# Gated backbone block with linear attention, spatial gating and convolutional feed-forward

A Trainium2 kernel in Tile, and a series of changes to it. Each change is traced through the code, then its result is given.

The kernel runs one 512-token backbone block. Weights pass through `specs` and `loads`: a DMA fills a `raw` tile, ScalarE copies it into an F32R high part `wh`, VectorE writes the remainder `wl`, and TensorE adds three partial products per block in PSUM. `weights(lead, ahead)` splits and loads a fixed distance in front of the matmuls, and `strassen` computes its large products from seven block products. Activations live in the slots of tags "h" and "l" and constants in `cp`; tracked tile accesses generate the semaphores, and a few manual edges fix instruction order.

## The inputs

The reference program's inputs, by name, type and shape:

~~~text
x: float32 [1, 512, 1024]
c: float32 [1, 1024]
ctx: float32 [1, 256, 1024]
c_ctx: float32 [1024]
w_ada: float32 [1, 1024, 6144]
b_ada: float32 [1, 6144]
norm1_g: float32 [1, 1024]
norm2_g: float32 [1, 1024]
w_in: float32 [1, 1024, 7200]
sgu_ln_g: float32 [1, 1024]
sgu_ln_b: float32 [1, 1024]
sgu_w: float32 [1, 8, 128, 128]
sgu_b: float32 [1, 8, 128]
gla_w2: float32 [1, 2, 16, 512]
gla_b2: float32 [1, 2, 512]
gla_norm_g: float32 [1, 1024]
w_br_a: float32 [1, 1024, 1024]
w_br_b: float32 [1, 1024, 1024]
w_o: float32 [1, 1024, 1024]
ffn_w_up: float32 [1, 1024, 5632]
ffn_conv_w: float32 [1, 3, 3, 2816]
ffn_conv_b: float32 [1, 2816]
ffn_w_down: float32 [1, 2816, 1024]
final_norm_g: float32 [1024]
~~~

## The kernel

This version passes the check below. Parts that the changes do not touch are left out, as marked.

~~~python
from contextlib import ExitStack
import concourse.bass as bass
import concourse.tile as tile
from concourse import mybir
from concourse.masks import make_identity
from concourse._compat import with_exitstack
F32 = mybir.dt.float32
F32R = mybir.dt.float32r
BF16 = mybir.dt.bfloat16
U32 = mybir.dt.uint32
AF = mybir.ActivationFunctionType
ALU = mybir.AluOpType
AX = mybir.AxisListType
P = 128
D = 1024
S = 512
LC = 256
KT = 8
NH = 4
FF = 2816
FT = 22
GW = 64
EPS = 1e-6
O_U, O_VS, O_Q, O_R, O_GA, O_GB, O_K, O_V, O_LR = 0, 1024, 2048, 2560, 3584, 4608, 5632, 6144, 7168
HEAP = 44
LATE = 27
AHEAD = 3
@with_exitstack
def backbone_kernel(
    stack: ExitStack,
    tc: tile.TileContext,
    x, c, ctx, c_ctx, w_ada, b_ada, norm1_g, norm2_g, w_in, sgu_ln_g, sgu_ln_b, sgu_w, sgu_b,
    gla_w2, gla_b2, gla_norm_g, w_br_a, w_br_b, w_o, ffn_w_up, ffn_conv_w, ffn_conv_b,
    ffn_w_down, final_norm_g, out,
):
    nc = tc.nc
    V, A, G, T = nc.vector, nc.scalar, nc.gpsimd, nc.tensor
    cp = stack.enter_context(tc.tile_pool(name="cp", bufs=1))
    wp = stack.enter_context(tc.tile_pool(name="wp", bufs=5))
    hp = stack.enter_context(tc.tile_pool(name="hp", bufs=HEAP))
    lp = stack.enter_context(tc.tile_pool(name="lp", bufs=LATE))
    sp = stack.enter_context(tc.tile_pool(name="sp", bufs=8))
    pm = stack.enter_context(tc.tile_pool(name="pm", bufs=4, space=bass.MemoryType.PSUM))
    pg = stack.enter_context(tc.tile_pool(name="pg", bufs=4, space=bass.MemoryType.PSUM))
    cnt = [0]
    def nm(s):
        cnt[0] += 1
        return f"{s}_{cnt[0]}"
    def heap(shape, dt=F32, s="h"):
        return hp.tile(shape, dt, tag="h", name=nm(s))
    def late(shape, dt=F32, s="l"):
        return lp.tile(shape, dt, tag="l", name=nm(s))
    def small(n, s="s"):
        return sp.tile([P, n], F32, tag=f"sm{n}", name=nm(s))
    def mm():
        return pm.tile([P, 512], F32, tag="mm", name=nm("mm"))
    def gl():
        return pg.tile([P, 512], F32, tag="gl", name=nm("gl"))
    def const(shape, s, dt=F32):
        return cp.tile(shape, dt, tag=s, name=s)
    dma = nc.sync.dma_start
    def traced():
        return nc.cur_bb.bb.instructions
    def in_order(start, *engines):
        last = {}
        for i in traced()[start:]:
            e = i.engine
            if e in engines:
                if e in last:
                    tc.add_manual_dep(i, last[e], mybir.DependencyInfo(
                        mybir.DependencyClass.NoSync, mybir.DependencyReason.DATA), reason="in_order")
                last[e] = i.name
    def behind(start, name):
        for i in traced()[start:]:
            tc.add_manual_dep(i, name, mybir.DependencyInfo(
                mybir.DependencyClass.NoSync, mybir.DependencyReason.DATA), reason="behind")
    def table_for(func):
        name = [i.name for i in traced() if i.engine == nc.scalar.engine][-1]
        start = len(traced())
        A.preload_act_table(func)
        behind(start, name)
    ident = const([P, P], "ident")
    make_identity(nc, ident)
    ones = const([P, P], "ones")
    G.memset(ones, 1.0)
    maskf = const([P, P], "maskf")
    G.affine_select(out=maskf, in_=ones, pattern=[[1, P]], base=0, channel_multiplier=-1,
                    compare_op=ALU.is_ge, fill=0.0)
    maskb = const([P, P], "maskb")
    G.affine_select(out=maskb, in_=ones, pattern=[[-1, P]], base=0, channel_multiplier=1,
                    compare_op=ALU.is_ge, fill=0.0)
    eps_t = const([P, 1], "eps_t")
    G.memset(eps_t, EPS)
    one_t = const([P, 1], "one_t")
    G.memset(one_t, 1.0)
    masks = (maskf.bitcast(U32), maskb.bitcast(U32))
    r8 = lambda ap: ap.rearrange("(a p) -> a p", p=P)
    adma = nc.scalar.dma_start
    A.preload_act_table_set("natural_log_exp_and_others")
    rows_a = late([72, P], s="rows")
    for o, ap in ((0, c[0]), (8, c_ctx), (16, norm1_g[0]), (24, b_ada[0])):
        adma(rows_a[o:o + ap.shape[0] // P, :], r8(ap))
    def tok_load(ap, n, pool):
        tiles = []
        for t in range(n):
            pair = [pool([P, 512], s="xin") for _ in range(2)]
            for hf in range(2):
                dma(pair[hf], ap[t * P:(t + 1) * P, hf * 512:(hf + 1) * 512])
            tiles.append(pair)
        return tiles
    START = len(traced())
    xin = tok_load(x[0], 4, heap)
    specs, loads, last_load = [], [], {}
    def raw_tile(kn, n):
        return wp.tile([P, kn, n], F32, tag="raw", name=nm("raw"), bufs=4)
    def split_new(raw, kn, n):
        wh = wp.tile([P, kn, n], F32R, tag="wh", name=nm("wh"))
        wl = wp.tile([P, kn, n], F32R, tag="wl", name=nm("wl"))
        A.copy(wh, raw)
        V.tensor_tensor(wl, raw, wh.bitcast(F32), op=ALU.subtract)
        return wh, wl
    def w_cols(w, c0, n=P, k0=0, kn=KT, scaled=False):
        ap = w[k0 * P:(k0 + kn) * P, c0:c0 + n].rearrange("(k p) c -> p k c", p=P)
        held = []
        def load():
            held.append(raw_tile(kn, n))
            dma(held[0], ap)
            last_load["cols"] = traced()[-1].name
        def split():
            if not scaled:
                return split_new(held.pop(), kn, n)
            raw = held.pop()
            wh = wp.tile([P, kn, n], F32R, tag="wh", name=nm("wh"))
            wl = wp.tile([P, kn, n], F32R, tag="wl", name=nm("wl"))
            for kk in range(kn):
                g_ = gng[:, k0 + kk:k0 + kk + 1]
                A.mul(wh[:, kk, :], raw[:, kk, :], g_)
                V.scalar_tensor_tensor(wl[:, kk, :], raw[:, kk, :], g_, wh[:, kk, :].bitcast(F32), op0=ALU.mult,
                                       op1=ALU.subtract)
            return wh, wl
        loads.append((len(specs), load))
        specs.append(split)
    def w_wide(w, scaled=False):
        for hf in range(2):
            for k in range(KT // 2):
                w_cols(w, hf * 512, 512, 2 * k, 2, scaled)
    def w_strassen(w, c0, add_b12=False, low_first=False):
        base = len(specs)
        blk = lambda kh, nh, j: w[(4 * kh + 2 * j) * P:(4 * kh + 2 * j + 2) * P, c0 + nh * 512:c0 + nh * 512 + 512]
        raws = {}
        tt = [None, None]
        def load_raw(name, kh, nh, j):
            def load():
                raws[name, j] = raw_tile(2, 512)
                dma(raws[name, j], blk(kh, nh, j).rearrange("(k p) c -> p k c", p=P))
                last_load[name] = traced()[-1].name
            return load
        def add_rows(j, kh, nh):
            for kk in range(2):
                G.dma_start(tt[j][kk], blk(kh, nh, j)[kk * P:(kk + 1) * P, :], accum_op=ALU.add)
        def load_b12(j):
            def load():
                load_raw("b12", 0, 1, j)()
                if add_b12:
                    G.dma_start(raws["b12", j], blk(0, 0, j).rearrange("(k p) c -> p k c", p=P), accum_op=ALU.add)
            return load
        def load_t(j):
            def load():
                tt[j] = [(late if low_first else heap)([P, 512], s="tt") for _ in range(2)]
                start = len(traced())
                for kk in range(2):
                    dma(tt[j][kk], blk(1, 1, j)[kk * P:(kk + 1) * P, :])
                if low_first:
                    behind(start, last_load["cols"])
                add_rows(j, 0, 1)
            return load
        def split_t(j):
            wh = wp.tile([P, 2, 512], F32R, tag="wh", name=nm("wh"))
            wl = wp.tile([P, 2, 512], F32R, tag="wl", name=nm("wl"))
            for kk in range(2):
                A.copy(wh[:, kk, :], tt[j][kk])
                V.tensor_tensor(wl[:, kk, :], tt[j][kk], wh[:, kk, :].bitcast(F32), op=ALU.subtract)
            return wh, wl
        def split_raw(name, j):
            return lambda: split_new(raws.pop((name, j)), 2, 512)
        def split_t2(j):
            def split():
                r11, r12 = raws.pop(("b11k", j)), raws["b12", j]
                if not add_b12:
                    V.tensor_tensor(r12, r12, r11, op=ALU.add)
                for kk in range(2):
                    V.tensor_tensor(tt[j][kk], tt[j][kk], r11[:, kk, :], op=ALU.add)
                w = split_t(j)
                add_rows(j, 1, 0)
                return w
            return split
        def split_b11(j):
            def split():
                raws["b11k", j] = raws["b11", j]
                return split_new(raws.pop(("b11", j)), 2, 512)
            return split
        js = range(2)
        b21, t1 = [split_raw("b21", j) for j in js], [split_raw("b12", j) for j in js]
        t4 = [lambda j=j: split_t(j) for j in js]
        specs.extend([split_b11(j) for j in js] + [(lambda j=j: split_t(j)) for j in js] + [split_t2(j) for j in js] +
                     (t1 + t4 + b21 if low_first else b21 + t1 + t4) + [split_raw("b22", j) for j in js])
        for o, fs in ((0, [load_raw("b11", 0, 0, j) for j in js]), (2, [load_t(j) for j in js]),
                      (4, [load_b12(j) for j in js]),
                      (10 if low_first else 6, [load_raw("b21", 1, 0, j) for j in js]),
                      (12 if low_first else 10, [load_raw("b22", 1, 1, j) for j in js])):
            loads.extend((base + o + j, fs[j]) for j in js)
    wi = w_in[0]
    for h in range(1, NH):
        if h > 1:
            w_cols(wi, O_V + h * 256, 256, 0, 4)
            w_cols(wi, O_V + h * 256, 256, 4, 4)
        for hh in ((1, 2), (3,), ())[h - 1]:
# ... lines 218 to 234 left out
    pos = [0, 0, 0]
    def stream_load(upto):
        while pos[0] < len(loads) and loads[pos[0]][0] < upto:
            loads[pos[0]][1]()
            pos[0] += 1
    def stream_split(upto):
        while pos[1] < min(upto, len(specs)):
            i = pos[1]
            stream_load(i + 1)
            splits[i] = specs[i]()
            pos[1] += 1
    def weights(lead=1, ahead=AHEAD):
        i = pos[2]
        pos[2] += 1
        stream_split(i + 1 + lead)
        stream_load(i + 1 + ahead)
        return splits.pop(i)
    GROUPS = (1, 1, 1, 1, 2, 2)
    NG = len(GROUPS)
    G0 = [sum(GROUPS[:i]) for i in range(NG)]
    fv = [tuple(wp.tile([P, 2, 512], dt, tag=tag, name=nm(tag), **kw)
                for tag, dt, kw in (("raw", F32, dict(bufs=4)), ("wh", F32R, {}), ("wl", F32R, {})))
          for _ in range(4)]
    fqk = []
    w_lr = late([P, KT, 32], s="w_lr")
    adma(w_lr, wi[:, O_LR:O_LR + 32].rearrange("(k p) c -> p k c", p=P))
    def ada_load(g):
        wa = []
        cg = GROUPS[g] * P
        nk = 512 // cg
        for kp in range(KT // nk):
            for kind in range(2):
                t_ = (heap if g in (3, 4) else late)([P, nk, cg], s="wa")
                c0 = kind * D + G0[g] * P
# ... lines 269 to 271 left out
    def first_load(i):
        rows = lambda c0, n: wi[2 * i * P:(2 * i + 2) * P, c0:c0 + n].rearrange("(k p) c -> p k c", p=P)
        dma(fv[i][0], rows(O_V, 512))
        raw = heap([P, 2, 2, P], s="qkraw")
# ... lines 276 to 302 left out
    def tick(n=1):
        for _ in range(n):
            while bg:
# ... lines 306 to 308 left out
                except StopIteration:
                    bg.pop(0)
    def drain():
        while bg:
            tick()
    def split_act(src, n=512, s="a", lo_pool=heap, hi_pool=heap, eng=None):
        hi = hi_pool([P, n], F32R, s=s + "h")
        lo = lo_pool([P, n], F32R, s=s + "l")
        (eng or V.tensor_copy)(hi, src)
        V.tensor_tensor(lo, src, hi.bitcast(F32), op=ALU.subtract)
        return hi, lo
    def prod_k(ps, w, acts, k, c0, n):
        wh, wl = w
        ah, al = acts[k]
        for i, (a, b) in enumerate(((wh, ah), (wh, al), (wl, ah))):
            T.matmul(ps, a[:, k, :], b[:, c0:c0 + n], start=(k == 0 and i == 0), stop=(k == KT - 1 and i == 2))
    def prod_cm(ps, w, acts, c0=0, n=512):
        for k in range(KT):
            prod_k(ps, w, acts, k, c0, n)
    def prods_cm(pss, ws, acts, c0, n, then=None):
        for k in range(KT):
            ah, al = acts[k]
            steps = [(u, z) for u in range(len(ws)) for z in range(3)]
            if k == 0:
                steps.sort(key=lambda uz: uz[1])
            for u, z in steps:
                wh, wl = ws[u]
# ... lines 336 to 346 left out
    def wide_step(ps, w, acts, t, k):
        wh, wl = w
        ah, al = acts(k, t)
        for i, (a, b) in enumerate(((ah, wh), (ah, wl), (al, wh))):
            T.matmul(ps, a, b[:, k % 2, :], start=(k == 0 and i == 0), stop=(k == KT - 1 and i == 2))
    def of_cols(acts):
        return lambda k, t: [z[:, t * P:(t + 1) * P] for z in acts[k]]
    def of_blocks(acts):
        return lambda k, t: [z[:, (k % 4) * P:(k % 4 + 1) * P] for z in acts[t, k // 4]]
# ... lines 356 to 376 left out
    def wide_kk(acts, done, step):
        wide_half(0, [mm() for _ in range(4)], acts, done, step, 2)
        wide_half(1, [gl() for _ in range(4)], acts, done, step, 2, 6)
    def strassen(acts, done, step, low_first=False):
        def prod(ps, name, again):
            for j in range(2):
                wh, wl = weights(3, 6)
                for t in range(2):
                    for kk in range(2):
                        ah, al = acts(name, 2 * j + kk, t)
                        first = j == 0 and kk == 0 and not again
                        for i, (a, b) in enumerate(((ah, wh), (ah, wl), (al, wh))):
                            T.matmul(ps[t], a, b[:, kk, :], start=(first and i == 0),
                                     stop=(j == 1 and kk == 1 and i == 2), skip_group_check=again)
                step()
        pair = lambda pool: [pool() for _ in range(2)]
        a = pair(mm)
        prod(a, "a11", False)
        b = pair(gl)
        for t in range(2):
            A.copy(b[t], a[t])
        e = pair(mm)
        prod(e, "s3", False)
        es = [heap([P, 512], s="es") for _ in range(2)]
        for t in range(2):
            A.copy(es[t], e[t])
        prod(b, "s2", True)
        c = pair(gl)
        for t in range(2):
            A.copy(c[t], b[t])
            V.tensor_tensor(b[t], b[t], es[t], op=ALU.add)
        def c11():
            prod(a, "a12", True)
            for t in range(2):
                done(0, t, a[t], 1.0)
        if not low_first:
            c11()
        prod(c, "s1", True)
        for t in range(2):
            V.tensor_tensor(es[t], c[t], es[t], op=ALU.add)
            done(1, 2 + t, es[t], -1.0)
        prod(b, "a22", True)
        for t in range(2):
            done(0, 2 + t, b[t], 1.0)
        if low_first:
            c11()
        prod(c, "s4", True)
        for t in range(2):
            done(1, t, c[t], -1.0)
    def rstd_of(ss, n, dim):
        r = small(n, "rstd")
        A.activation(r, ss, AF.Sqrt, bias=eps_t, scale=1.0 / dim)
        V.reciprocal(r, r)
        return r
    def columns(rows, n, name, bank=mm):
        ps = bank()
        T.transpose(ps[:, :n], rows, ident[:n, :n])
        cols_ = const([P, n], name)
        V.tensor_copy(cols_, ps[:, :n])
        return cols_
    vec_a = columns(rows_a, 72, "vec_a")
    cT, n1g, bada = vec_a[:, 0:16], vec_a[:, 16:24], vec_a[:, 24:72]
    sg = small(16, "sg")
    A.activation(sg, cT, AF.Exp, scale=-1.0)
    V.tensor_scalar(sg, sg, 1.0, None, op0=ALU.add)
    V.reciprocal(sg, sg)
    cs = const([P, KT, 32], "cs")
    V.memset(cs, 0.0)
    V.tensor_tensor(cs[:, :, 0], cT[:, 0:8], sg[:, 0:8], op=ALU.mult)
    V.tensor_tensor(cs[:, :, 1], cT[:, 8:16], sg[:, 8:16], op=ALU.mult)
    selm = const([P, 4], "selm")
    for i in range(4):
        V.tensor_tensor(selm[:, i:i + 1], ident[:, 32 * (i // 2) + i % 2:32 * (i // 2) + i % 2 + 1],
                        ident[:, 64 + 32 * (i // 2) + i % 2:64 + 32 * (i // 2) + i % 2 + 1], op=ALU.add)
    bsc1 = const([P, 8], "bsc1")
    V.tensor_scalar(bsc1, bada[:, 8:16], 1.0, None, op0=ALU.add)
    sel96 = const([P, 3, 32], "sel96")
    V.tensor_tensor(sel96[:, 0, :], ident[:, 0:32], ident[:, 32:64], op=ALU.add)
    for i in (64, 96):
        V.tensor_tensor(sel96[:, 0, :], sel96[:, 0, :], ident[:, i:i + 32], op=ALU.add)
    V.tensor_copy(sel96[:, 1:3, :], sel96[:, 0:1, :].to_broadcast([P, 2, 32]))
    def norm_sq(pair, hf, ss):
        junk = heap([P, 512], BF16, s="junk")
        A.activation(junk, pair[hf], AF.Square, accum_out=ss[:, hf:hf + 1])
# ... lines 461 to 467 left out
    def rstd_b(v, r):
        t_ = small(1, "t")
        V.tensor_tensor(t_, r, r, op=ALU.mult)
        V.scalar_tensor_tensor(t_, t_, -0.5, v, op0=ALU.mult, op1=ALU.mult)
        V.scalar_tensor_tensor(r, t_, 1.5, r, op0=ALU.add, op1=ALU.mult)
    def norm_scale(pair, r, split=False):
        V.tensor_scalar(pair[0], pair[0], r, None, op0=ALU.mult)
        if split:
            A.mul(pair[1], pair[1], r)
        else:
            V.tensor_scalar(pair[1], pair[1], r, None, op0=ALU.mult)
    def norm_tiles(tiles, then):
        n = len(tiles)
        ss = [small(2, "ss") for _ in range(n)]
        todo = [(t, hf) for t in range(n) for hf in range(2)]
        sq = lambda: norm_sq(tiles[todo[0][0]], todo[0][1], ss[todo.pop(0)[0]]) if todo else None
        vr = [None] * n
        sq()
# ... lines 486 to 495 left out
    STRICT = len(traced())
    xps = [(mm, gl)[k < 1 or k > 4]() for k in range(KT - 1)]
    def x_turn(ps, t, k):
        T.transpose(ps[:, t * P:(t + 1) * P], xin[t][k // 4][:, (k % 4) * P:(k % 4 + 1) * P], ident)
    fx = [heap([P, S], s="xT") for _ in range(KT)]
    def x_out(k, ps, eng):
        eng(fx[k], ps)
# ... lines 503 to 509 left out
    for i in range(10):
        T.matmul(xps[1][:, :256], ones, ident.unsqueeze(1).to_broadcast([P, 2, P]), start=True, stop=True)
    am, bm_ = const([P, KT, 2], "am"), const([P, KT, 2], "bm")
    def first_high(i):
        for raw, wh, _ in (fqk[i], fv[i]):
            A.copy(wh, raw)
    def first_low(i):
        for raw, wh, wl in (fqk[i], fv[i]):
            V.tensor_tensor(wl, raw, wh.bitcast(F32), op=ALU.subtract)
    hx, hc, fc = [], [], []
    def ada_dot(g):
        cg = GROUPS[g] * P
        wa = was.pop(g)
        nk = 512 // cg
        aps = gl()
        for k in range(KT):
            for kind in range(2):
                j = kind + 2 * (k % 2)
                T.matmul(aps[32 * j:32 * j + 32, :cg], cs[:, k, :], wa[2 * (k // nk) + kind][:, k % nk, :],
                         start=(k < 2), stop=(k >= KT - 2), tile_position=(0, 32 * j))
        return [heap([P, cg], s="asb"), aps[:, :cg]]
# ... lines 531 to 573 left out
    def lr_stack(dst, ps):
        V.tensor_copy(dst, ps)
        V.tensor_tensor(dst[64:96, :], ps[64:96, :], dst[64:96, :].bitcast(F32), op=ALU.subtract)
    def lr_part(ps, f, k0):
        for k in range(k0, k0 + 4):
            j = 32 * (k % 4)
            T.matmul(ps[j:j + 32, :], w_lr[:, k, :], f[k], start=(k < 4), stop=(k >= 4), tile_position=(0, j))
    def lr_out(dst, sb, n):
        ps = gl()
        T.matmul(ps[:96, :n], sel96.rearrange("p a b -> p (a b)"), sb, start=True, stop=True)
        lr_stack(dst, ps[:96, :n])
    QS = float(P) ** -0.5
# ... lines 586 to 611 left out
    def split_ps(hi, lo, ps):
        A.copy(hi, ps)
        V.tensor_tensor(lo, ps, hi.bitcast(F32), op=ALU.subtract)
    heads = [dict() for _ in range(NH)]
    o_tok = []
    def v_tiles(h):
        heads[h]["vx"] = [[late([P, 2, 256], F32R, s="vx") for _ in range(2)] for _ in range(2)]
        heads[h]["vc"] = [late([P, 2, 256], F32R, s="vc") for _ in range(2)]
# ... lines 620 to 643 left out
    AT = {0: 1, 1: 0, 2: 1, 3: 1, 4: 0}
    for k in range(KT):
# ... lines 646 to 649 left out
        if k == 6:
            norm_tiles(cin, lambda t: None)
            stream_split(1)
        if k == KT - 1:
# ... lines 654 to 681 left out
        if k % 4 == 3:
            lr_part(lrp, fx, k - 3)
    k1 = splits.pop(0)
    pos[2] = 1
    kps = gl()
# ... lines 687 to 699 left out
    for d in range(2):
        t_ = late([P, 4, P], s="pmask")
        G.memset(t_, 0.0)
        pmask.append(t_)
    lrc = heap([96, LC], F32R, s="lrc")
    oss = const([P, NH, 4], "oss")
    def gate_col(h):
        return ([b2[:, d * 4 + h:d * 4 + h + 1] for d in range(2)],
                [w2s[d][:, h * P:(h + 1) * P] for d in range(2)])
    def step_zc(h):
        zc_head(h)
        zc_tail(h)
    def zc_head(h):
        S_ = heads[h]
        bcol, wz = gate_col(h)
        zc = gl()
        for d in range(2):
            T.matmul(zc[:, d * LC:(d + 1) * LC], wz[d], lrc, start=True, stop=True)
        l = heap([P, 2, LC], s="lc")
        m = heap([P, 2, LC], s="mc")
        for d in range(2):
            A.activation(l[:, d, :], zc[:, d * LC:(d + 1) * LC], AF.Abs, bias=bcol[d])
        for d in range(2):
            V.tensor_scalar(m[:, d, :], zc[:, d * LC:(d + 1) * LC], bcol[d], 0.0, op0=ALU.add, op1=ALU.min)
        S_["zc"] = l, m
    def zc_tail(h):
        S_ = heads[h]
        l, m = S_.pop("zc")
        A.activation(l, l, AF.Exp, scale=-1.0)
        A.activation(l, l, AF.Ln, bias=one_t)
        for d in range(2):
            r = slice(None, None, -1 if d == 0 else 1)
            V.tensor_tensor_scan(m[:, d, r], m[:, d, r], l[:, d, r], 0.0, op0=ALU.add, op1=ALU.subtract)
            G.memset(l[:, d, LC - 1:LC] if d == 0 else l[:, d, 0:1], 1.0)
            A.activation(l[:, d, d:LC - 1 + d], m[:, d, 1 - d:LC - d], AF.Exp, scale=1.0 / 16)
        S_["ec"] = l
    def step_zx(h):
        zx_head(h)
        zx_tail(h)
    def zx_head(h):
        S_ = heads[h]
# ... lines 741 to 755 left out
    def zx_tail(h):
        S_ = heads[h]
        lx, mx = S_.pop("zx")
        for t_ in lx:
            A.activation(t_, t_, AF.Exp, scale=-1.0)
# ... lines 761 to 785 left out
    def step_decay(h):
        S_ = heads[h]
        kx, qx, kc = kxs.pop(h), qxs.pop(h), kcs.pop(h)
        v4 = lambda ap: ap.rearrange("p (i t) -> p i t", i=4)
        S_["q"], S_["k"] = [], []
        for d in range(2):
# ... lines 792 to 794 left out
            S_["q"].append(S_["eq"][d])
        V.tensor_tensor(S_["ec"], S_["ec"], kc.unsqueeze(1).to_broadcast([P, 2, LC]), op=ALU.mult)
    def mm3(ps, a, b, start, stop):
        for z, (p_, q_) in enumerate(((a[0], b[0]), (a[0], b[1]), (a[1], b[0]))):
            T.matmul(ps, p_, q_, start=(start and z == 0), stop=(stop and z == 2))
# ... lines 800 to 805 left out
    def step_transpose(h):
        S_ = heads[h]
# ... lines 808 to 823 left out
    def step_scores(h):
        S_ = heads[h]
# ... lines 826 to 835 left out
    def split_st(pair, raw):
        A.copy(pair[0], raw)
        V.tensor_tensor(pair[1], raw, pair[0].bitcast(F32), op=ALU.subtract)
    def step_s0(h):
        S_ = heads[h]
# ... lines 841 to 853 left out
    def step_u(h, n0, n1):
        S_ = heads[h]
# ... lines 856 to 866 left out
    def step_o(h, part):
        S_ = heads[h]
# ... lines 869 to 881 left out
    def hook():
        if hooks:
            f = hooks.pop(0)
            f[0](*f[1:])
# ... lines 886 to 896 left out
    def o_tiles(h):
        heads[h]["o"] = [late([P, 2, 256], s="o") for _ in range(2)]
        o_tok.append(heads[h]["o"])
# ... lines 900 to 926 left out
    for t in range(2):
# ... lines 928 to 935 left out
        if t == 0:
            lrp = gl()
            for k0 in (0, 4):
                lr_part(lrp[:, :LC], fc, k0)
            lsc = heap([P, LC], s="lsc")
            A.copy(lsc, lrp[:, :LC])
            lr_out(lrc, lsc, LC)
            step_zc(0)
    ctx_k(0, lambda k: [z[:, 1, k % 2, :] for z in fqk[k // 2][1:]])
    step_decay(0)
    o_tiles(0)
    ctx_k(1, lambda k: [z[:, k, :] for z in k1])
    hooks += steps(0)
    x_unit(qxs, 1)
# ... lines 950 to 968 left out
    def sgu_turn(i):
        ps = gl()
        for g in range(4):
            T.transpose(ps[:, g * P:(g + 1) * P], sw[i][:, g, :], ident)
        V.tensor_copy(swT[i], ps)
    def sgu_bias(i):
        ps = gl()
        T.matmul(ps, ones, swT[i], start=True, stop=True)
        for g in range(4):
            V.scalar_tensor_tensor(sgb[i][:, g, :], ps[:, g * P:(g + 1) * P],
# ... lines 979 to 981 left out
    vraw = [[None] * 4 for _ in range(2)]
    stats = const([P, 4, 2, 6], "stats")
    def vs_done(hf, t, ps):
        vraw[hf][t] = late([P, 512], s="vr")
        A.activation(vraw[hf][t], ps, AF.Gelu)
        V.bn_stats(stats[:, t, hf, :], vraw[hf][t])
    wide_tm(of_cols(hx), vs_done, hook)
    while hooks:
        hook()
    mv = const([P, 4, 2], "mv")
    for t in range(4):
        V.bn_aggr(mv[:, t, :], stats[:, t, :, :])
    var = const([P, 5, 4], "var")
    V.tensor_scalar(var[:, 1:5, :], oss, 1.0 / 256, None, op0=ALU.mult)
    V.tensor_copy(var[:, 0, :], mv[:, :, 1])
    A.activation(var, var, AF.Sqrt, bias=eps_t, scale=1.0)
    V.reciprocal(var, var)
    vrs, ors = var[:, 0, :], var[:, 1:5, :]
    vnb = const([P, 4], "vnb")
    V.scalar_tensor_tensor(vnb, mv[:, :, 0], -1.0, vrs, op0=ALU.mult, op1=ALU.mult)
    def vs_norm(g):
        for t in range(4):
            A.activation(vsn[g][:, t, :], vraw[g // 4][t][:, (g % 4) * P:(g % 4 + 1) * P], AF.Identity,
                         bias=vnb[:, t:t + 1], scale=vrs[:, t:t + 1])
# ... lines 1006 to 1008 left out
    def ada2(kinds):
        cs0 = {"g1": 2048, "sh": 3072, "sc": 4096, "g2": 5120}
        todo_ = [(kind, j, cs0[kind] + j * 512) for kind in kinds for j in range(2)]
        acc = []
        for _, _, c0 in todo_:
            a_ = late([P, 512], s="acc")
            G.memset(a_, 0.0)
            dma(a_[0:1, :], b_ada[0:1, c0:c0 + 512])
            acc.append(a_)
        for k in range(KT):
            for a_, (_, _, c0) in zip(acc, todo_):
                w_ = late([P, 512], s="wa2")
                dma(w_, w_ada[0, k * P:(k + 1) * P, c0:c0 + 512])
                V.scalar_tensor_tensor(a_, w_, cs[:, k, 0:1], a_, op0=ALU.mult, op1=ALU.add)
                yield
        parts = []
        for a_ in acc:
            parts.append(split_act(a_, s="acc", eng=A.copy, lo_pool=late, hi_pool=late))
            yield
        for (ah, al), (kind, j, _) in zip(parts, todo_):
            ps = ada_bank[0]()
            T.matmul(ps, ones_r, ah, start=True, stop=False)
            T.matmul(ps, ones_r, al, start=False, stop=True)
            if kind in ("g1", "g2"):
                t_ = late([P, 512], s=kind)
                A.copy(t_, ps)
                bc_g[kind, j] = t_
            else:
                t_ = heap([P, 4, P], s="dg")
                V.tensor_tensor(t_, ps.rearrange("p (b r) -> p b r", b=4),
                                ident.unsqueeze(1).to_broadcast([P, 4, P]), op=ALU.mult)
                if kind not in cols:
                    cols[kind] = const([P, 8], "col_" + kind)
                V.reduce_sum(cols[kind][:, j * 4:j * 4 + 4], t_, axis=AX.X)
            yield
    crow = [late([110, P], s="crow") for _ in range(2)]
    cw = ffn_conv_w[0].rearrange("a b (f p) -> (a b f) p", p=P)
    dma(crow[0], cw[0:110])
    dma(crow[1][0:88, :], cw[110:198])
    dma(crow[1][88:110, :], r8(ffn_conv_b[0]))
    ccol = const([P, 220], "ccol")
    def conv_cols(i):
        ps = gl()
        T.transpose(ps[:, :110], crow[i], ident[:110, :110])
        V.tensor_copy(ccol[:, i * 110:(i + 1) * 110], ps[:, :110])
    bg.extend([ada2(("g1", "sh")), ada2(("sc",))])
    ones_r = const([P, P], "ones_r", F32R)
    V.tensor_copy(ones_r, ones)
    a_act = []
    def sgu_part(j, ug):
        ps = gl()
        for t in range(4):
            T.matmul(ps[:, t * P:(t + 1) * P], vsn[j][:, t, :], swT[j // 4][:, j % 4, :], start=True, stop=True)
        s_ = heap([P, 4, P], s="sg")
        V.scalar_tensor_tensor(s_, ps.rearrange("p (t r) -> p t r", t=4), lng[:, j:j + 1],
                               sgb[j // 4][:, j % 4, :].unsqueeze(1).to_broadcast([P, 4, P]), op0=ALU.mult, op1=ALU.add)
        V.tensor_tensor(ug, s_.rearrange("p t r -> p (t r)"), ug, op=ALU.mult)
        a_act.append(split_act(ug, s="a", eng=A.copy))
    prev = None
    vs_norm(0)
    for j in range(KT):
# ... lines 1070 to 1073 left out
        A.activation(ug, ps, AF.Gelu)
        if prev is not None:
            sgu_part(*prev)
        prev = (j, ug)
# ... lines 1078 to 1084 left out
    def hx_sums():
        a11, a21, a12, a22 = ([[z[:, c:c + 256] for z in hx[k0 + k]] for k in range(4)]
                              for k0, c in ((0, 0), (0, 256), (4, 0), (4, 256)))
        sums["a11"], sums["a12"], sums["a22"] = a11, a12, a22
        f_ = lambda z: z.bitcast(F32)
        s4_t = None
        for k in range(4):
# ... lines 1092 to 1123 left out
        def go():
            ps = bank()
            for kk in range(4):
                T.transpose(ps[:, kk * P:(kk + 1) * P], src[:, kk * P:(kk + 1) * P], ident)
            dst[key] = split_act(ps, s="tr", eng=A.copy, lo_pool=lo_pool)
        return go
    def do(n=1):
        for _ in range(n):
            if todo:
                todo.pop(0)()
    def br_a_done(hf, t, ps):
        br[t][hf] = late([P, 512], s="br")
        A.copy(br[t][hf], ps)
# ... lines 1137 to 1148 left out
    def ga_done(hf, t, src, sign):
        sg_ = src if sign < 0 and t > 1 else heap([P, 512], s="sga")
        A.activation(sg_, src, AF.Sigmoid, scale=sign)
        V.tensor_tensor(br[t][hf], br[t][hf], sg_, op=ALU.mult)
# ... lines 1153 to 1156 left out
    def gb_done(hf, t, src, sign):
        gb[t][hf] = src if sign < 0 and t > 1 else heap([P, 512], s="sgb")
        A.activation(gb[t][hf], src, AF.Sigmoid, scale=sign)
# ... lines 1160 to 1180 left out
    def r_step():
        count[0] += 1
        if count[0] > 10:
            do()
# ... lines 1185 to 1189 left out
    def mg_turn(t, hf):
        s_, u, f_ = gb[t][hf], t % 2, lambda z: z.bitcast(F32)
        def split(name, src, scale=1.0):
            hi, lo = heap([P, 512], F32R, s="mh"), heap([P, 512], F32R, s="ml")
            if scale == 1.0:
                A.copy(hi, src)
                V.tensor_tensor(lo, src, f_(hi), op=ALU.subtract)
            else:
                A.mul(hi, src, scale)
                V.scalar_tensor_tensor(lo, src, scale, f_(hi), op0=ALU.mult, op1=ALU.subtract)
            mg[name, u] = hi, lo
        def go():
# ... lines 1202 to 1222 left out
            else:
                split("a12", ps)
                q = mf.pop(("a11", u))
                V.tensor_tensor(q, q, ps, op=ALU.subtract)
                split("s4", q)
# ... lines 1228 to 1237 left out
    def br_b_step():
        count[0] += 1
        if count[0] > 1:
            do()
        tick(2)
    wide_tm(of_blocks(ob), br_b_done, br_b_step, (2, 0, 3, 1))
    drain()
    am2 = const([P, 8], "am2")
    V.tensor_scalar(am2, cols["sc"], 1.0, None, op0=ALU.add)
    V.tensor_tensor(am2, am2, n2g, op=ALU.mult)
    bm2 = cols["sh"]
    x1 = []
    def x1_load():
        start = len(traced())
        for t in range(4):
            row = []
            for hf in range(2):
                t_ = late([P, 512], s="x1")
                dma(t_, x[0, t * P:(t + 1) * P, hf * 512:(hf + 1) * 512])
                row.append(t_)
            x1.append(row)
        behind(start, last_load["b12"])
    ss2 = const([P, 4, 2], "ss2")
    h2 = [(heap([P, S], F32R, s="h2h"), heap([P, S], F32R, s="h2l")) for _ in range(KT)]
    def norm2_root(t):
        s_ = small(1, "n2s")
        V.reduce_sum(s_, ss2[:, t, :], axis=AX.X)
        return rstd_of(s_, 1, D)
# ... lines 1266 to 1272 left out
    def norm2_part(hf, k2):
# ... lines 1274 to 1280 left out
        for kk in range(2):
# ... lines 1282 to 1287 left out
            A.activation(fk, pk, AF.Identity, bias=bm2[:, k:k + 1], scale=am2[:, k:k + 1])
            if not on_act:
                V.tensor_copy(hh, fk)
            V.tensor_tensor(hl, fk, hh.bitcast(F32), op=ALU.subtract)
    def wo_gate(hf, t, src):
        tmp = late([P, 512], s="yt")
        V.tensor_tensor(tmp, src, bc_g["g1", hf], op=ALU.mult)
        return tmp
    def wo_add(hf, t, tmp, sign):
        V.tensor_tensor(x1[t][hf], x1[t][hf], tmp, op=ALU.add if sign > 0 else ALU.subtract)
    def wo_sq(hf, t, tmp):
        A.activation(tmp, x1[t][hf], AF.Square, accum_out=ss2[:, t, hf:hf + 1])
    tmps = {}
    def wo_done(hf, t, src, sign):
        if hf and t < 2:
            tmps[hf, t] = wo_gate(hf, t, src)
            if t == 1:
                low_norm()
            return
        tmp = wo_gate(hf, t, src)
        wo_add(hf, t, tmp, sign)
        if t < 2:
            tmps[hf, t] = tmp
            return
        wo_sq(hf, t, tmp)
        if hf == 0:
            norm2_xs((t,), (norm2_root(t),))
            if t == 3:
                order_from.append(len(traced()))
    order_from = []
    def low_norm():
        sq = [(0, 0), (0, 1), (1, 0), (1, 1)]
        root = []
        for k2 in range(4):
            norm2_part(1, k2)
            if k2 == 0:
                for t in range(2):
                    wo_add(1, t, tmps[1, t], -1.0)
            if k2:
                for hf, t in ([], sq[:2], sq[2:3], sq[3:])[k2]:
                    wo_sq(hf, t, tmps.pop((hf, t)))
        root = [norm2_root(t) for t in range(2)]
        norm2_xs((0, 1), root)
    count[0] = 0
    def wo_step():
        count[0] += 1
        if count[0] == 1:
            x1_load()
            table_for(AF.Sqrt)
        if count[0] == 14:
            stream_split(pos[2] + 4)
        do()
    strassen(lambda name, k, t: [z[:, k * P:(k + 1) * P] for z in mg[name, t]], wo_done, wo_step, True)
    gact, s12, s4 = [], [], []
    flat = lambda z: z.rearrange("p r w -> p (r w)")
    def token_sums(p):
        e, o = flat(gact[2 * p]), flat(gact[2 * p + 1])
        s = late([P, 2, 256], s="s12")
        if p % 2 == 0:
            s4.append(late([P, 2, 256], s="s4"))
        V.tensor_tensor(s[:, 0, :], o[:, 256:], e[:, 256:], op=ALU.subtract)
        V.tensor_tensor(s[:, 1, :], s[:, 0, :], e[:, :256], op=ALU.add)
        V.tensor_tensor(e[:, 256:], e[:, :256], e[:, 256:], op=ALU.subtract)
        V.tensor_tensor(s4[-1][:, p % 2, :], s[:, 1, :], o[:, :256], op=ALU.subtract)
        s12.append(s)
    def conv_steps(f, pa, pv, keep=False):
        wcol = lambda tap: ccol[:, tap * FT + f:tap * FT + f + 1]
        a_ = heap([P, 8, GW], s="ca")
        A.copy(a_, pa)
        acc = heap([P, 8, GW], s="cacc")
        A.activation(acc, pa, AF.Identity, bias=ccol[:, 198 + f:199 + f], scale=wcol(4))
# ... lines 1359 to 1364 left out
        for n_, tap in enumerate((0, 1, 2, 3, 5, 6, 7, 8)):
# ... lines 1366 to 1368 left out
            o = acc[:, r0:r1, c0:c1]
            V.scalar_tensor_tensor(o, a_[:, r0 + dy:r1 + dy, c0 + dx:c1 + dx], wcol(tap), o, op0=ALU.mult, op1=ALU.add)
            if n_ % 2:
                yield
# ... lines 1373 to 1376 left out
    def conv_part(f, pa, pv):
        for _ in conv_steps(f, pa, pv):
            pass
# ... lines 1380 to 1392 left out
    conv_part(0, pss[0], pss[1])
    conv_part(1, pss[2], pss[3])
    NP = FT // 2
    wd = ffn_w_down[0]
    tokens = lambda k: wd[k * P:(k + 1) * P, :]
    dloads, dq = [], {}
    def d_raw(kind, p):
        if kind == "b22":
            t_ = heap([P, 512], s="b22")
            dma(t_, tokens(2 * p + 1)[:, 512:])
            G.dma_start(t_, tokens(2 * p)[:, 512:], accum_op=ALU.add)
        else:
            t_ = wp.tile([P, 2, 512], F32, tag="raw", name=nm("raw"), bufs=4)
            dma(t_, tokens(2 * p + (kind == "rb")).rearrange("p (a c) -> p a c", c=512))
        dq[kind, p] = t_
    for p in range(NP):
        dloads += [("ra", p), ("b22", p)]
    dloads += [("rb", p) for p in range(NP)]
    dpos = [0]
    def d_load(upto):
        while dpos[0] < min(upto, len(dloads)):
            d_raw(*dloads[dpos[0]])
            dpos[0] += 1
    def d_pair():
        return tuple(wp.tile([P, 2, 512], F32R, tag=tag, name=nm(tag)) for tag in ("wh", "wl"))
    def split_into(wh, wl, raw):
        A.copy(wh, raw)
        V.tensor_tensor(wl, raw, wh.bitcast(F32), op=ALU.subtract)
    t2, ops = {}, {}
    def x_prep(p):
        d_load(2 * p + 7)
        ra, b22 = dq.pop(("ra", p)), dq["b22", p]
        t2[p] = heap([P, 512], s="t2")
        w = d_pair()
# ... lines 1427 to 1436 left out
    def t_prep(kind, ps_):
        w = d_pair()
        for j, p in enumerate(ps_):
            src = dq.pop(("b22", p)) if kind == "t3" else t2[p]
            split_into(w[0][:, j, :], w[1][:, j, :], src)
        return w
    t4_pos = [0]
    def t4_sums(upto):
        while t4_pos[0] < min(upto, NP):
            p = t4_pos[0]
            G.dma_start(t2[p], tokens(2 * p + 1)[:, :512], accum_op=ALU.add)
            t4_pos[0] += 1
    def rb_prep(p):
        d_load(2 * NP + p + 3)
        t4_sums(p + 4)
        rb = dq.pop(("rb", p))
        w = d_pair()
        split_into(*w, rb)
# ... lines 1455 to 1463 left out
    def down(ps, act, t, w, j, first, last, c0=0, n=512, again=False):
        gh, gl_ = act
        for i, (a, b) in enumerate(((gh, 0), (gh, 1), (gl_, 0))):
            T.matmul(ps, a[:, t * P:(t + 1) * P], w[b][:, j, c0:c0 + n], start=(first and i == 0),
                     stop=(last and i == 2), skip_group_check=again)
# ... lines 1469 to 1472 left out
    NX = len(units)
    for g in groups[:-2]:
        units += [("rb", (p,)) for p in g] + [("t4", g)]
    units += [("rb", (p,)) for p in range(groups[-2][0], NP)] + [("t4", g) for g in groups[-2:]]
    TAIL = groups[-2][0]
    tw = {}
    LEAD = 2
    def prep(i):
        if i < len(units):
            kind, g = units[i]
            tw[i] = x_prep(g[0]) if kind == "x" else rb_prep(g[0]) if kind == "rb" else t_prep(kind, g)
# ... lines 1484 to 1509 left out
    def out_step(pv, hf, t, c0, n, part):
        tmp, xv = out_add(pv, hf, t, c0, n)
        A.activation(tmp, xv, AF.Square, accum_out=ss3[:, t, part:part + 1])
    def first_half(pv, hf, t):
        out_step(pv, hf, t, 0, 512, 0)
        xg[t] = late([P, 512], s="xg")
        V.tensor_tensor(xg[t], x1[t][hf], fng[hf], op=ALU.mult)
# ... lines 1517 to 1526 left out
    def out_first(t, hf):
        A.mul(xg[t], xg[t], root[t])
        adma(out[0, t * P:(t + 1) * P, (1 - hf) * 512:(2 - hf) * 512], xg[t])
    def out_last(t, hf):
        V.scalar_tensor_tensor(x1[t][hf], x1[t][hf], root[t], fng[hf], op0=ALU.mult, op1=ALU.mult)
        dma(out[0, t * P:(t + 1) * P, hf * 512:(hf + 1) * 512], x1[t][hf])
# ... lines 1533 to 1579 left out
    MAIN = len(units) - 5
# ... lines 1581 to 1630 left out
_INS = ['x', 'c', 'ctx', 'c_ctx', 'w_ada', 'b_ada', 'norm1_g', 'norm2_g', 'w_in', 'sgu_ln_g', 'sgu_ln_b', 'sgu_w',
        'sgu_b', 'gla_w2', 'gla_b2', 'gla_norm_g', 'w_br_a', 'w_br_b', 'w_o', 'ffn_w_up', 'ffn_conv_w', 'ffn_conv_b',
        'ffn_w_down', 'final_norm_g']
_OUTS = [((1, 512, 1024), 'float32')]
def kernel(**inputs):
# ... lines 1636 to 1642 left out
    for name in _INS:
        a = _np.ascontiguousarray(inputs[name])
        arrays[f"in_{name}_dram"] = a
        args.append(nc.dram_tensor(f"in_{name}_dram", a.shape, _mybir.dt.from_np(a.dtype), kind="ExternalInput").ap())
    for i, (shape, dtype) in enumerate(_OUTS):
        dt = _mybir.dt.from_np(_np.dtype(dtype))
        args.append(nc.dram_tensor(f"out_{i}_dram", shape, dt, kind="ExternalOutput").ap())
# ... lines 1650 to 1655 left out
~~~

## The check

Each version is built for the chip and then run in the instruction-level simulator with its race detector on. The run must end, and the outputs must be finite and agree with the reference within bounds. A version can fail by a data race (a PSUM bank conflict among them), a semaphore race, a deadlock, NaN or inf, wrong values, a read of memory that it has not written, or a refusal by the build. The simulator fills memory that was never written with NaN and refuses most reads of bytes that still belong to an earlier tile. Tile gives a tile its slot at its first write; tiles of one tag take their slots in the order in which the code first writes them, while other ready work may be reordered; a deadlock over slots is found when the kernel is built.

## Change 1, to the kernel above

~~~diff
--- before.py
+++ after.py
@@ -185,12 +185,13 @@
             return lambda: split_new(raws.pop((name, j)), 2, 512)
         def split_t2(j):
             def split():
-                r11, r12 = raws.pop(("b11k", j)), raws["b12", j]
-                if not add_b12:
-                    V.tensor_tensor(r12, r12, r11, op=ALU.add)
+                r11, r12 = raws["b11k", j], raws["b12", j]
                 for kk in range(2):
                     V.tensor_tensor(tt[j][kk], tt[j][kk], r11[:, kk, :], op=ALU.add)
                 w = split_t(j)
+                raws.pop(("b11k", j))
+                if not add_b12:
+                    V.tensor_tensor(r12, r12, r11, op=ALU.add)
                 add_rows(j, 1, 0)
                 return w
             return split
@@ -1297,11 +1298,13 @@
         V.tensor_tensor(x1[t][hf], x1[t][hf], tmp, op=ALU.add if sign > 0 else ALU.subtract)
     def wo_sq(hf, t, tmp):
         A.activation(tmp, x1[t][hf], AF.Square, accum_out=ss2[:, t, hf:hf + 1])
-    tmps = {}
+    tmps, later = {}, []
     def wo_done(hf, t, src, sign):
         if hf and t < 2:
             tmps[hf, t] = wo_gate(hf, t, src)
             if t == 1:
+                for low in later:
+                    low()
                 low_norm()
             return
         tmp = wo_gate(hf, t, src)
~~~

The change moves `split_t2`'s addition into `r12` behind `split_t` and makes `wo_done` call every entry of a new list `later` before `low_norm`. Two things are to be checked: whether `r12` holds its sum before `split_raw("b12", j)` reads it, with the `b11k` raw slot released in time for later loads, and whether the loop over `later` leaves the order of writes before `low_norm` valid.

`split_t` reads `tt[j][kk]` and its own `wh`, and writes a new `wh` and `wl`, so neither operand of `V.tensor_tensor(r12, r12, r11, op=ALU.add)` changes while the sum waits behind it. `specs.extend` puts the `split_t2` entries at offsets 4 and 5. The `split_raw("b12", j)` entries follow at 6 and 7 with `low_first`, at 8 and 9 without. `stream_split` runs entries in index order, so the sum is written before it is read.

The `raw` tag has four slots, filled here by two b11 and two b12 blocks. The last read of `r11` still lies inside its own entry. Under `weights(3, 6)`, entry 4 is split at pair index 1, when pair 0 already has its matmuls, and entry 5 at index 2, when pairs 0 and 1 have theirs, so `split_t` gets a pair slot without any later load. A fifth `raw` load therefore waits on a sum that never waits on it.

`tmps, later = {}, []` creates `later`, and the diff's only other use is the loop. It makes zero calls, and `low_norm()` follows `wo_gate` with the same writes before it.

Verdict: it passes the check.

Result: the version passed the check.

## Change 2, to the kernel above

~~~diff
--- before.py
+++ after.py
@@ -81,13 +81,16 @@
         behind(start, name)
     ident = const([P, P], "ident")
     make_identity(nc, ident)
-    ones = const([P, P], "ones")
-    G.memset(ones, 1.0)
+    ones_w = late([P, P], s="ones")
+    G.memset(ones_w, 1.0)
+    ones_r = const([P, P], "ones_r", F32R)
+    V.tensor_copy(ones_r, ones_w)
+    ones = ones_r.bitcast(F32)
     maskf = const([P, P], "maskf")
-    G.affine_select(out=maskf, in_=ones, pattern=[[1, P]], base=0, channel_multiplier=-1,
+    G.affine_select(out=maskf, in_=ones_w, pattern=[[1, P]], base=0, channel_multiplier=-1,
                     compare_op=ALU.is_ge, fill=0.0)
     maskb = const([P, P], "maskb")
-    G.affine_select(out=maskb, in_=ones, pattern=[[-1, P]], base=0, channel_multiplier=1,
+    G.affine_select(out=maskb, in_=ones_w, pattern=[[-1, P]], base=0, channel_multiplier=1,
                     compare_op=ALU.is_ge, fill=0.0)
     eps_t = const([P, 1], "eps_t")
     G.memset(eps_t, EPS)
~~~

The change fills a `late` tile `ones_w`, copies it into an F32R constant `ones_r` at the start, and makes `ones` a bitcast view of that constant. Two things are to be checked: whether the one slot of tag `ones_r` in `cp` is available to the later `V.tensor_copy(ones_r, ones)`, and whether every matmul that takes `ones` accepts the view and reads 1.0 from it.

`const` returns `cp.tile(shape, dt, tag=s, name=s)`, and `cp` has `bufs=1`, so tag `ones_r` owns one slot. `V.tensor_copy(ones_r, ones_w)` at the top writes the first tile and takes that slot; `ones = ones_r.bitcast(F32)` views the same bytes. Further down, unchanged code again runs `ones_r = const([P, P], "ones_r", F32R)`, followed by `V.tensor_copy(ones_r, ones)`. Rebinding the Python name leaves `ones` on the first tile.

The second tile gets its slot at its first write, which is this copy. The slot is free only once every access to the first tile is done, and the copy reads that tile through `ones`. The copy waits for a release that waits for the copy: two tiles must be live and there is one slot.

At the second place, the warm-up matmuls into `xps[1]` and the one in `sgu_bias` receive an F32 operand holding the memset's 1.0, as the old tile gave them. Nothing blocks there. The circle at the copy cannot open, and `T.matmul(ps, ones_r, ah, start=True, stop=False)` in `ada2` stands behind it.

Verdict: it deadlocks.

Result: the version deadlocked.

~~~text
DeadlockException: Deadlock detected!
Tile ones_r_2990 (needed by I-2991, InstTensorCopy from kernel.py::1059) is waiting for a slot of tag 'ones_r' (without tag= or offset=, a tile's tag is its name) of pool 'cp' (bufs=1); all of that tag's slots are held by ones_r_83.
Tile raw_844_4039 (needed by I-4040, InstDMACopy from kernel.py::158) is waiting for a slot of tag 'raw' of pool 'wp' (bufs=4); all of that tag's slots are held by raw_796_3815, raw_809_3873, raw_828_3947, raw_831_3972.
Tile wh_836_3995 (needed by I-3997, InstTensorCopy from kernel.py::184) is waiting for a slot of tag 'wh' of pool 'wp' (bufs=5); all of that tag's slots are held by wh_807_3869, wh_816_3921, wh_824_3935, wh_826_3941, wh_829_3964.
If the tiles on a line above must be live at the same time, raise bufs= for their tag or give some of them another tag.
[cut]
~~~

## Change 3, to the kernel above

~~~diff
--- before.py
+++ after.py
@@ -202,6 +202,14 @@
         js = range(2)
         b21, t1 = [split_raw("b21", j) for j in js], [split_raw("b12", j) for j in js]
         t4 = [lambda j=j: split_t(j) for j in js]
+        if low_first:
+            kept = {}
+            def split_both(j):
+                stream_load(base + 11 + j)
+                kept[j] = split_raw("b21", j)()
+                return split_t(j)
+            t4 = [lambda j=j: split_both(j) for j in js]
+            b21 = [lambda j=j: kept.pop(j) for j in js]
         specs.extend([split_b11(j) for j in js] + [(lambda j=j: split_t(j)) for j in js] + [split_t2(j) for j in js] +
                      (t1 + t4 + b21 if low_first else b21 + t1 + t4) + [split_raw("b22", j) for j in js])
         for o, fs in ((0, [load_raw("b11", 0, 0, j) for j in js]), (2, [load_t(j) for j in js]),
~~~

The change makes the `low_first` form of `w_strassen` split each `b21` block just before the matching `t4` block and keep the pair in `kept` until its turn. Two things are to be checked: whether the five `wh` and `wl` slots hold the kept pairs beside the others without a circular wait, and whether `stream_load(base + 11 + j)` issues each `b21` load into an obtainable `raw` slot before its split.

Counted from `base`, t2 is at entries 4-5, t1 at 6-7, t4 at 8-9, b21 at 10-11. `weights(3, 6)` at index i splits through entry i+3 before the matmuls of i. At i = 5, entry 8 writes two pairs; with 5, 6 and 7 that makes five, and pair 4 has its matmuls already. At i = 6, entry 9 writes two more. The first takes pair 5's slot; the second waits for pair 6.

Pair 6's matmuls come later in the code, but they read a pair and activations and add into `c` banks, all written before this split. They run and free the slot, so no circle forms. Entries 10 and 11 only run `kept.pop(j)`, and entry 12 at i = 9 finds three pairs held.

`stream_load` issues every load below its argument, and the b21 loads carry `base` + 10 and + 11, so `base + 11 + j` covers block j. In fact i+1+6 reaches 11 at i = 4 and 12 at i = 5. The four `raw` slots held b11 and b12, last read in entries 4 to 7, all split by i = 4. Each load gets a slot ahead of its split.

Verdict: it passes the check.

Result: the version passed the check.
